# A change to a kernel

A Trainium2 kernel in raw Bass. Each change is traced through the code before it is run; then its result is given, and at the end why.

## The inputs

From the reference program:

~~~python
D_MODEL = 2048
BATCH = 1
SEQ = 256
DEPTH = 1
GRID_W = 64
MIX_WIDTH = D_MODEL
NA_WIDTH = D_MODEL // 4
NA_HEAD_DIM = 64
NA_HEADS = NA_WIDTH // NA_HEAD_DIM
NA_WIN_ROWS = 8
NA_WIN_COLS = 16
RW_WIDTH = 3 * D_MODEL // 8
RW_HEAD_DIM = 64
RW_HEADS = RW_WIDTH // RW_HEAD_DIM
DECAY_LORA = 64
ICLR_LORA = 64
GATE_LORA = 128
RET_WIDTH = MIX_WIDTH - NA_WIDTH - RW_WIDTH
RET_HEAD_DIM = 128
RET_HEADS = RET_WIDTH // RET_HEAD_DIM
RET_CHUNK = 128
NA_IN_COLS = 3 * NA_WIDTH
RW_IN_COLS = 3 * RW_WIDTH + 2 * DECAY_LORA + 2 * ICLR_LORA + GATE_LORA
RET_IN_COLS = 4 * RET_WIDTH
IN_COLS = NA_IN_COLS + RW_IN_COLS + RET_IN_COLS
D_FF = 4 * D_MODEL
NORM_EPS = 1e-6
LNX_EPS = 64e-5
kernel_name = 'hybrid_natten_rwkv7_retention_encoder'
_drawn_inputs = setup_inputs
def setup_inputs(seed: int = 0) -> dict:
    key = jax.random.key(seed)
    ks = jax.random.split(key, 24)
    f32 = jnp.float32
    def nrm(k, shape, scale):
        return jax.random.normal(k, shape, f32) * scale
    def gain(k, shape, base=1.0):
        return base + 0.05 * jax.random.normal(k, shape, f32)
    return {
        'x': nrm(ks[0], (BATCH, SEQ, D_MODEL), 1.0),
        'pre_mix_g': gain(ks[1], (DEPTH, D_MODEL)),
        'w_in': nrm(ks[2], (DEPTH, D_MODEL, IN_COLS), D_MODEL ** -0.5),
        'na_rpb': nrm(ks[3], (DEPTH, NA_HEADS, 2 * NA_WIN_ROWS - 1, 2 * NA_WIN_COLS - 1), 0.5),
        'rw_mu_prev': jax.random.uniform(ks[4], (DEPTH, RW_IN_COLS), f32, 0.0, 0.5),
        'rw_mu_next': jax.random.uniform(ks[5], (DEPTH, RW_IN_COLS), f32, 0.0, 0.5),
        'rw_w0': jax.random.uniform(ks[6], (DEPTH, 2, RW_WIDTH), f32, -4.0, 1.0),
        'rw_w2': nrm(ks[7], (DEPTH, 2, DECAY_LORA, RW_WIDTH), 0.5 * DECAY_LORA ** -0.5),
        'rw_a0': nrm(ks[8], (DEPTH, 2, RW_WIDTH), 0.5),
        'rw_a2': nrm(ks[9], (DEPTH, 2, ICLR_LORA, RW_WIDTH), 0.5 * ICLR_LORA ** -0.5),
        'rw_k_k': gain(ks[10], (DEPTH, RW_WIDTH), 0.85),
        'rw_k_a': gain(ks[11], (DEPTH, RW_WIDTH), 1.0),
        'rw_r_k': nrm(ks[12], (DEPTH, RW_HEADS, RW_HEAD_DIM), 0.1),
        'rw_g2': nrm(ks[13], (DEPTH, GATE_LORA, RW_WIDTH), GATE_LORA ** -0.5),
        'rw_lnx_g': gain(ks[14], (DEPTH, RW_WIDTH)),
        'rw_lnx_b': nrm(ks[15], (DEPTH, RW_WIDTH), 0.02),
        'w_out': nrm(ks[16], (DEPTH, MIX_WIDTH, D_MODEL), MIX_WIDTH ** -0.5),
        'post_mix_g': gain(ks[17], (DEPTH, D_MODEL)),
        'pre_mlp_g': gain(ks[18], (DEPTH, D_MODEL)),
        'w_up': nrm(ks[19], (DEPTH, D_MODEL, D_FF), D_MODEL ** -0.5),
        'w_down': nrm(ks[20], (DEPTH, D_FF, D_MODEL), D_FF ** -0.5),
        'post_mlp_g': gain(ks[21], (DEPTH, D_MODEL)),
    }
def setup_inputs(seed=0):
    import zlib
    import numpy as np
    out = dict(_drawn_inputs(seed))
    spreads = {}
    factors = {'rw_w2': 2.84, 'rw_k_k': 4.04, 'rw_lnx_b': 5.356}
    for name, (base, spread) in spreads.items():
        noise = np.random.default_rng([zlib.crc32(name.encode()), seed]).standard_normal(out[name].shape)
        drawn = base * np.exp(spread * noise) if base else spread * noise
        out[name] = __import__('jax').numpy.asarray(drawn.astype(out[name].dtype))
    for name, factor in factors.items():
        out[name] = (out[name] * factor).astype(out[name].dtype)
    return out
~~~

## The kernel

This version passes the check below. Parts that the changes do not touch are left out, as marked.

~~~python
from contextlib import ExitStack
import math
import numpy as np
import concourse.bass as bass
from concourse import mybir
ALU = mybir.AluOpType
ACT = mybir.ActivationFunctionType
F32 = mybir.dt.float32
F32R = mybir.dt.float32r
AX_X = mybir.AxisListType.X
ds = bass.ds
P = 128
T = 256
TT = T // P
D = 2048
KT = D // P
NA_W, RW_W, RET_W = D // 4, 3 * D // 8, 3 * D // 8
NA_HEADS, NA_HD = NA_W // 64, 64
GRID_W, ROWS, WIN = 64, T // 64, 16
NA_T, RW_CT, RET_CT = 3 * NA_W // P, RW_W // P, RET_W // P
RW_T = 3 * RW_CT + 3
RET_T = 4 * RET_CT
W_IN_T = NA_T + RW_T + RET_T
FF = 4 * D
FF_T = FF // P
C = 64
NC = T // C
LEVELS = [2, 4, 8, 16, 32]
EPS, LNX_EPS = 1e-6, 64e-5
DECAY = math.exp(-0.5)
UNIT = 2048
RAW = 4
OUT_FIRST = W_IN_T
UP_FIRST = OUT_FIRST + KT
DOWN_FIRST = UP_FIRST + FF_T
VEC = {}
# ... lines 37 to 41 left out
VEC_N = _at
CST = {}
# ... lines 44 to 48 left out
CST_N = _at
def constants():
    c = np.zeros((P, CST_N), np.float32)
    def put(name, a):
        c[:, CST[name][0]:CST[name][1]] = a.reshape(P, -1)
    put("ident", np.eye(P, dtype=np.float32))
    half = np.arange(P) // C
# ... lines 56 to 94 left out
def layer(nc, x, pre_mix_g, w_in, na_rpb, rw_mu_prev, rw_mu_next, rw_w0, rw_w2, rw_a0, rw_a2, rw_k_k, rw_k_a,
          rw_r_k, rw_g2, rw_lnx_g, rw_lnx_b, w_out, post_mix_g, pre_mlp_g, w_up, w_down, post_mlp_g,
          cst_d, decay_d, out):
    with ExitStack() as ctx:
        def sb(name, shape, dt=F32):
            return ctx.enter_context(nc.sbuf_tensor(name, shape, dt))
        def sem(name):
            return ctx.enter_context(nc.semaphore(name))
# ... lines 103 to 112 left out
        ARENA = 24640
        arena = sb("arena", [P, ARENA])
        psum = ctx.enter_context(nc.psum_tensor("psum", [P, 8, 512], F32))
        bank = [psum[:, b] for b in range(8)]
        scores = psum[:, 2:4].rearrange("p e (t k) -> p e t k", t=TT)
        def const(name):
            return cst[:, CST[name][0]:CST[name][1]]
        def vect(name):
            return vec[:, VEC[name][0]:VEC[name][1]]
# ... lines 122 to 127 left out
        def cut(at, *shape):
            n = int(np.prod(shape))
            assert at + n <= ARENA, (at, n)
            v = arena[:, at:at + n]
            names = "abcd"[:len(shape)]
            if len(shape) == 1:
                return v
            return v.rearrange(f"p ({' '.join(names)}) -> p {' '.join(names)}",
                               **{k: s for k, s in zip(names[1:], shape[1:])})
# ... lines 137 to 143 left out
        L = a0_ + 7680
# ... lines 145 to 160 left out
        zd = cut(L, 2 * NC, 2, C)
# ... lines 162 to 164 left out
        gs = cut(L + 3840, 2, C)
        state = cut(L + 3968, 2, C)
        state_dec = cut(L + 4096, 2, C)
        vst = cut(L + 4224, T)
        ar, bms, abd, bkt, uv, ec = [], [], [], [], [], []
        for q, (mem, at) in enumerate(((arena, L + 4480), (raw[:].rearrange("p r n -> p (r n)"), 0))):
            ar.append(mem[:, at:at + 1536].rearrange("p (d c n) -> p d c n", d=2, c=NC))
            bms.append(mem[:, at + 1536:at + 3584].rearrange("p (n t) -> p n t", t=P))
            abd.append(mem[:, at + 3584:at + 4608].rearrange("p (n t) -> p n t", t=P))
            bkt.append(mem[:, at + 4608:at + 5632].rearrange("p (e n k) -> p e n k", e=2, k=C))
            uv.append(mem[:, at + 5632:at + 6656].rearrange("p (n e v) -> p n e v", e=2, v=C))
            ec.append(small[:, 16 + 8 * q:24 + 8 * q].rearrange("p (d c) -> p d c", d=2))
        gate = cut(a0_, RW_CT, T)
        g2s = cut(a0_ + 3072, RW_W)
# ... lines 179 to 186 left out
        W_ = L + 6400
# ... lines 188 to 206 left out
        s = {n: sem(n) for n in (
# ... lines 208 to 212 left out
            "cum_ready", "exp_ready", "kb_ready", "bonus_in", "kd_scaled", "kd_summed", "pool_passed", "act_passed", "v_copied", "tilde_ready", "bm_done", "a_done",
            "bkt_done", "vb_done", "bm_ready", "a_ready", "bkt_ready", "vb_ready", "zd_ready", "t_done", "zt_ready", "p0_ready", "pe_passed",
            "p1_done", "v_part", "p1_ready", "q_done", "z_ready", "gy_done", "g_low", "g_high", "u_done", "u_low", "u_high",
            "s_done", "s_ready", "dec_ready", "y_done", "y_copied", "y_added", "rw_cleared",
            "ln_ms", "ln_root", "ln_ready", "gate_done", "gate_ready", "yt_done", "y_rw_ready",
            "bias_ready", "vna_done", "vna_ready", "k_copied", "q_ready", "sc_done", "mx_ready", "p_ready", "rinv_ready",
            "pt_done", "pt_ready", "o_done", "yq_ready", "yqt_done", "y_na_hi", "y_na_lo",
# ... lines 220 to 225 left out
        block = ctx.enter_context(nc.Block())
        def stream(eng, first, count, convert, drain=None):
            quads = count // 4
            convert(first, 0)
# ... lines 230 to 245 left out
        def raw_landed(eng, c, i):
            eng.wait_ge(raw_in[c % RAW], 16 * (i + c // RAW + 1))
        def link(eng, counter, name, ins):
            counter[0] += 1
            ins.then_inc(s[name], 1)
            eng.wait_ge(s[name], counter[0])
        def stand(eng, name, value, passed):
            eng.wait_ge(s[name], value)
            eng.sem_inc(s[passed], 1)
        def tile_of(view, i):
            return view[:, ds(i, 1), :].rearrange("p a t -> p (a t)")
        def rw_tiles(eng, prepare, level, chunk):
            def turn(t, p, first=False, last=False):
                if not last:
                    prepare(t, p)
                for n in range(len(LEVELS)):
                    pieces = chunk(t - 1, 1 - p, n) if not first and n < NC else None
                    if not last:
                        level(t, p, n, pieces)
                    elif pieces:
                        for piece in pieces:
                            piece()
            turn(0, 0, first=True)
            with eng.Fori(0, (RW_CT - 2) // 2) as i:
                turn(2 * i + 1, 1)
                turn(2 * i + 2, 0)
            turn(RW_CT - 1, 1)
            turn(RW_CT, 0, last=True)
        def chunks(view):
            return view.rearrange("p (c t) -> p c t", t=C)
        RW_PAIRS, NR_PAIRS, UP_PAIRS = (RW_T + 1) // 2, (NA_T + RET_T) // 2, FF_T // 2
        @block.sync
        def _(sp):
            sp.dma_start(x_in, x[0].rearrange("(t p) d -> p t d", p=P)).then_inc(s["x_in"], 16)
            sp.dma_start(cst[:], cst_d).then_inc(s["consts_in"], 16)
            for name, v in (("g1", pre_mix_g), ("g2", pre_mlp_g), ("mup", rw_mu_prev), ("mun", rw_mu_next),
# ... lines 282 to 285 left out
                sp.dma_start(vstage[a:b, :], v.rearrange("l (t p) -> (l t) p", p=P)).then_inc(s["vec_in"], 16)
            def fetch(c, i, src, wait=True):
                if wait:
                    sp.wait_ge(s["lo_done"], 4 * i + c - RAW + 1)
                dst = raw[:, c % RAW, :]
                if len(src.shape) == 3:
                    dst = dst.rearrange("p (k c) -> p k c", k=KT)
                sp.dma_start(dst, src).then_inc(raw_in[c % RAW], 16)
# ... lines 294 to 297 left out
            def columns(view, tile):
                return view[:, :, ds(tile * P, P)]
            def rows(view, tile):
                return view[:, ds(tile, 1), :].rearrange("p k c -> p (k c)")
            for n in range(RAW):
                fetch(n, 0, columns(w_in_v, NA_T + n), wait=False)
            with sp.Fori(0, (RW_T - 5) // 4) as i:
                for k in range(4):
# ... lines 306 to 344 left out
        def _(pool):
            step = [0]
            def nxt(ins):
                link(pool, step, "pool_step", ins)
# ... lines 349 to 352 left out
            pool.dma_start(a2s, rw_a2.rearrange("l d r c -> (l d r) c")).then_inc(s["lora_in"], 16)
            pool.wait_ge(s["lora_free"], 2 * RW_CT)
            pool.wait_ge(s["kk_ready"], 1)
            for q in range(2):
                pool.memset(abd[q], 0.0).then_inc(s["rw_cleared"], 1)
            def prepare(t, p):
                k_i = tile_of(zk, t)
                for d in range(2):
                    stand(pool, "kd_scaled", 2 * t + (d + 1), "pool_passed")
                    pool.tensor_tensor(kd[:, d], kd[:, d], k_i, ALU.mult).then_inc(s["pool_step"], 1)
                    if d == 1:
                        stand(pool, "tilde_ready", 2 * t + 1, "pool_passed")
                    pool.tensor_tensor(bn, tile_of(kkn, t), tile_of(rate[:, d], t), ALU.mult).then_inc(s["kb_ready"], 1)
                pool.wait_ge(s["pool_step"], 2 * t + 2)
                pool.tensor_tensor(tmp, kd[:, 0], kd[:, 1], ALU.add).then_inc(s["kd_summed"], 1)
                stand(pool, "vb_done", t, "pool_passed")
                pool.tensor_copy(vst, tile_of(zv, t)).then_inc(s["v_copied"], 1)
            def level(t, p, n, pieces):
                for piece in pieces or ():
                    piece()
            def chunk(b, q, n):
                def decay_state():
                    stand(pool, "s_ready", 3 * b + n, "pool_passed")
                    for d in range(2):
                        c = n if d == 0 else NC - 1 - n
                        last = pool.tensor_scalar(state_dec[:, d], state[:, d], ec[q][:, d, c:c + 1], None, ALU.mult)
                    last.then_inc(s["dec_ready"], 1)
                return [decay_state] if n in (1, 2) else []
            rw_tiles(pool, prepare, level, chunk)
# ... lines 382 to 385 left out
            for h in range(NA_HEADS):
                b_h = bias[:, h].rearrange("p t (r c) -> p (t r) c", c=GRID_W)
                pool.tensor_tensor(b_h, b_h, win, ALU.add).then_inc(s["bias_ready"], 1)
            pool.wait_ge(s["bank_free"], RW_PAIRS + NR_PAIRS)
            with pool.Fori(0, NA_T // 3) as i:
# ... lines 391 to 410 left out
        def _(dve):
            step = [0]
            def nxt(ins):
                link(dve, step, "dve_step", ins)
# ... lines 415 to 429 left out
            dve.tensor_scalar(small[:, 32:32 + RW_CT], vect("ka"), -1.0, 1.0, ALU.mult, ALU.add)
            dve.tensor_scalar(small[:, 48:48 + RW_CT], vect("kk"), -1.0, None, ALU.mult).then_inc(s["coef_ready"], 1)
            def split_h(gain):
                for k in range(KT):
                    dve.wait_ge(s["h_hi"], gain[1] + k + 1)
                    dve.scalar_tensor_tensor(act_lo[:, k], bank[2 + k % 6][:, 0:T], vect(gain[0])[:, k:k + 1],
                                             act_hi[:, k].bitcast(F32), ALU.mult, ALU.subtract).then_inc(s["h_lo"], 1)
            split_h(("g1", 0))
            def lo(c, i):
                dve.wait_ge(s["hi_done"], 4 * i + c + 1)
                if not (isinstance(i, int) and 4 * i + c < 2):
                    dve.wait_ge(s["gemm_done"], 4 * i + c - 1)
                dve.tensor_tensor(w_lo[:, c % 2], raw[:, c % RAW], w_hi[:, c % 2].bitcast(F32),
                                  ALU.subtract).then_inc(s["lo_done"], 1)
# ... lines 444 to 461 left out
            dve.tensor_tensor(kkn, kkn, kk_ss, ALU.mult).then_inc(s["kk_ready"], 1)
            dve.wait_ge(s["kk_ready"], 1)
            dve.wait_ge(s["lora_free"], 2 * RW_CT)
            dve.wait_ge(s["rw_cleared"], 2)
            def prepare(t, p):
                kk_i, r_i, v_i = tile_of(kkn, t), tile_of(zr, t), tile_of(zv, t)
                dve.wait_ge(s["z_ready"], 2 * t)
                for d in range(2):
                    s_i = tile_of(sig_w[:, d], t)
                    if d == 1:
                        dve.wait_ge(s["exp_ready"], 6 * t + 3)
                    dve.tensor_tensor_scan(cs, keep, s_i, 0.0, ALU.mult, ALU.add).then_inc(s["cum_ready"], 1)
                    dve.wait_ge(s["cum_ready"], 5 * t + (2 * d + 1))
                    if d == 0:
                        dve.tensor_tensor(ce, cs, s_i, ALU.subtract).then_inc(s["cum_ready"], 1)
                    else:
                        dve.tensor_tensor(chunks(ce), chunks(cs)[:, :, C - 1:C].broadcast_to([P, NC, C]), chunks(cs),
                                          ALU.subtract).then_inc(s["cum_ready"], 1)
                        dve.wait_ge(s["cum_ready"], 5 * t + 4)
                        dve.tensor_tensor(cs, ce, s_i, ALU.add).then_inc(s["cum_ready"], 1)
                    dve.wait_ge(s["exp_ready"], 6 * t + (3 * d + 3))
                    dve.wait_ge(s["kb_ready"], 2 * t + (d + 1))
                    last_t = C - 1 if d == 0 else 0
                    dve.tensor_copy(ec[p][:, d], chunks(e_inc)[:, :, last_t])
# ... lines 486 to 490 left out
                    dve.tensor_tensor(k_[:, :, C:2 * C], chunks(kd[:, d]), chunks(e_inv), ALU.mult)
                    dve.scalar_tensor_tensor(k_[C:P, :, 2 * C:3 * C], chunks(bn)[C:P], -1.0, chunks(e_inv)[C:P],
                                             ALU.mult, ALU.mult).then_inc(s["tilde_ready"], 1)
                dve.wait_ge(s["kd_summed"], t + 1)
                dve.scalar_tensor_tensor(tmp, tmp, vect("rk")[:, ds(t, 1)], r_i, ALU.mult, ALU.mult).then_inc(
                    s["bonus_in"], 1)
                for d in range(2):
# ... lines 498 to 505 left out
                for e in range(2):
                    h = slice(e * C, e * C + C)
                    for d in range(2):
                        last = dve.tensor_tensor(abd[p][h, d * NC:(d + 1) * NC, h], a_ps[h, d],
                                                 lower[h, d].unsqueeze(1).broadcast_to([C, NC, C]), ALU.mult)
                last.then_inc(s["a_ready"], 1)
                dve.wait_ge(s["bm_ready"], 4 * t + 4)
# ... lines 513 to 519 left out
                for d in range(2):
                    dve.wait_ge(s["p0_ready"], 2 * t + (d + 1))
                    dve.tensor_tensor(zd[:, d * NC:(d + 1) * NC], p1s[:, d * NC:(d + 1) * NC].unsqueeze(2).broadcast_to(
                        twice), eye.unsqueeze(1).unsqueeze(1).broadcast_to(twice), ALU.add).then_inc(s["zd_ready"], 1)
                dve.wait_ge(s["vb_done"], t + 1)
                uv_d = uv[p].rearrange("p (d c) e v -> p d c e v", d=2)
# ... lines 526 to 531 left out
            def level(t, p, n, pieces):
                for d in range(2):
                    half = slice(d * NC, (d + 1) * NC)
                    if pieces:
                        pieces[d]()
                    dve.wait_ge(s["p1_done"], 10 * t + (2 * n + d + 1))
                    dve.tensor_tensor(p1s[:, half], bank[4 + d][:, 0:T].rearrange("p (n t) -> p n t", t=C),
                                      off[:, n + 1].unsqueeze(1).broadcast_to([P, NC, C]),
                                      ALU.mult).then_inc(s["p1_ready"], 1)
                if pieces:
                    pieces[2]()
                for d in range(2):
                    half = slice(d * NC, (d + 1) * NC)
                    q_ps = bank[4 + d][:, T:2 * T].rearrange("p (n t) -> p n t", t=C)
                    dve.wait_ge(s["q_done"], 10 * t + (2 * n + d + 1))
                    if n < len(LEVELS) - 1:
                        dve.tensor_tensor(zd[:, half], q_ps.unsqueeze(2).broadcast_to(twice), zd[:, half],
                                          ALU.add).then_inc(s["zd_ready"], 1)
                    else:
                        for e in range(2):
                            h = slice(e * C, e * C + C)
                            last = dve.tensor_tensor(abd[p][h, half, h], q_ps[h], zd[h, half, 0], ALU.add)
                        last.then_inc(s["z_ready"], 1)
                if pieces:
                    pieces[3]()
            def chunk(b, q, n):
                gy = [bank[e][:, 0:2 * C].rearrange("p (d v) -> p d v", d=2) for e in range(2)]
                both = slice(n, 2 * NC - n, 2 * NC - 1 - 2 * n)
                def g():
                    dve.wait_ge(s["gy_done"], 4 * b + (n + 1))
                    dve.tensor_copy(gs[C:P], gy[1][C:P]).then_inc(s["g_high"], 1)
                def u():
                    dve.wait_ge(s["u_done"], 4 * b + (n + 1))
                    dve.tensor_copy(uv[q][C:P, both, 1], bank[3][C:P, 0:2 * C].rearrange("p (d v) -> p d v", d=2)).then_inc(
                        s["u_high"], 1)
                def new_state():
                    if n == NC - 1:
                        return
                    dve.wait_ge(s["s_done"], 3 * b + (n + 1))
                    if n:
                        dve.wait_ge(s["dec_ready"], 2 * b + n)
                    for d in range(2):
                        c = n if d == 0 else NC - 1 - n
                        new = bank[3][:, d * C:(d + 1) * C]
                        if n == 0:
                            last = dve.tensor_scalar(state[:, d], new, ec[q][:, d, c:c + 1], None, ALU.mult)
                        else:
                            last = dve.scalar_tensor_tensor(state[:, d], new, ec[q][:, d, c:c + 1], state_dec[:, d],
                                                            ALU.mult, ALU.add)
                    last.then_inc(s["s_ready"], 1)
                def add_y():
                    if n < 2:
                        return
                    dve.wait_ge(s["y_done"], 4 * b + (n + 1))
                    dve.wait_ge(s["y_copied"], 2 * b + 2)
                    y_i = chunks(tile_of(zk, b))
                    order = slice(NC - 1 - n, n + 1, 2 * n - NC + 1)
                    dve.tensor_tensor(y_i[0:C, order], gy[1][0:C], y_i[0:C, order], ALU.add)
                    dve.tensor_tensor(y_i[C:P, order], gy[0][C:P], y_i[C:P, order], ALU.add).then_inc(s["y_added"], 1)
                return g, u, new_state, add_y
            rw_tiles(dve, prepare, level, chunk)
            dve.wait_ge(s["y_added"], 2 * RW_CT)
            y = zk.rearrange("p i (c v) -> p (i c) v", v=C)
            N = RW_CT * NC
# ... lines 596 to 696 left out
            def lo_down(c, i):
                lo(c, i)
                m = c - DOWN_FIRST
                dve.wait_ge(s["uhi_done"], 4 * i + m + 1)
                dve.tensor_tensor(u_lo[:, c % 2], u[:, ds(4 * i + m, 1), :].rearrange("p a t -> p (a t)"),
                                  u_hi[:, c % 2].bitcast(F32), ALU.subtract).then_inc(s["ulo_done"], 1)
# ... lines 703 to 714 left out
        def _(act):
            def norm_sums(src, junk_, sums, name, waits):
                for t in range(TT):
                    act.wait_ge(*waits(t))
                    act.activation(junk_[:, t], src[:, t], ACT.Square, accum_out=sums[:, t:t + 1]).then_inc(s[name], 1)
# ... lines 720 to 723 left out
            def split_h(gain):
                for k in range(KT):
                    act.wait_ge(s["xt_done"], gain[1] + k + 1)
                    act.activation(act_hi[:, k], bank[2 + k % 6][:, 0:T], ACT.Copy,
                                   scale=vect(gain[0])[:, k:k + 1]).then_inc(s["h_hi"], 1)
            split_h(("g1", 0))
            act.wait_ge(s["coef_ready"], 2)
            def hi(c, i):
                raw_landed(act, c, i)
                if not (isinstance(i, int) and 4 * i + c < 2):
                    act.wait_ge(s["gemm_done"], 4 * i + c - 1)
                act.activation(w_hi[:, c % 2], raw[:, c % RAW], ACT.Copy).then_inc(s["hi_done"], 1)
            def to_zs(k, i):
                n = 2 if not (isinstance(i, int) and 2 * i + k == RW_PAIRS - 1) else 1
                act.wait_ge(s["gemm_done"], 4 * i + 2 * k + n)
                act.wait_ge(s["pad_free"], 2 * i + k + 1)
                ps = bank[k % 2][:, 0:n * T]
                act.activation(zpad[:, k % 2, 0:n, 1:T + 1], ps.rearrange("p (a t) -> p a t", a=n), ACT.Copy)
                for j in range(n):
                    ct = 4 * i + 2 * k + j
                    last = act.activation(zs[:, ds(ct, 1), :].rearrange("p a t -> p (a t)"), ps[:, j * T:(j + 1) * T],
                                          ACT.Copy, scale=small[:, ds(ct + 64, 1)])
                last.then_inc(s["bank_free"], 1)
# ... lines 747 to 768 left out
                act.activation(kk_ss[:, 2 * n:2 * n + 2].rearrange("p a t -> p (a t)"), bank[2 + n], ACT.Sqrt).then_inc(
                    s["kk_root"], 1)
            act.wait_ge(s["kk_ready"], 1)
            def prepare(t, p):
                stand(act, "z_ready", 2 * t, "act_passed")
                for d in range(2):
                    act.activation(kd[:, d], tile_of(rate[:, d], t), ACT.Identity, bias=small[:, ds(t + 32, 1)],
                                   scale=vect("ka")[:, ds(t, 1)]).then_inc(s["kd_scaled"], 1)
                for d in range(2):
                    act.wait_ge(s["cum_ready"], 5 * t + (3 * d + 2))
                    if d == 1:
                        act.wait_ge(s["tilde_ready"], 2 * t + 1)
                    act.activation(e_inc, cs, ACT.Exp, scale=-DECAY).then_inc(s["exp_ready"], 1)
                    act.activation(e_exc, ce, ACT.Exp, scale=-DECAY).then_inc(s["exp_ready"], 1)
                    act.activation(e_inv, cs, ACT.Exp, scale=DECAY).then_inc(s["exp_ready"], 1)
                act.wait_ge(s["bkt_done"], t + 1)
                for e in range(2):
                    act.activation(bkt[p][:, e], bank[4 + e].rearrange("p (n k) -> p n k", k=C), ACT.Copy).then_inc(
                        s["bkt_ready"], 1)
            def level(t, p, n, pieces):
                for d in range(2):
                    if pieces:
                        pieces[d]()
                    t_ps = bank[6 + d].rearrange("p (n t) -> p n t", t=P)
                    act.wait_ge(s["t_done"], 10 * t + (2 * n + d + 1))
                    for e in range(2):
                        h = slice(e * C, e * C + C)
                        last = act.activation(zt[h, d * NC:(d + 1) * NC], t_ps[h, :, h], ACT.Copy)
                    last.then_inc(s["zt_ready"], 1)
                if pieces:
                    pieces[2]()
            def chunk(b, q, n):
                gy = [bank[e][:, 0:2 * C].rearrange("p (d v) -> p d v", d=2) for e in range(2)]
                both = slice(n, 2 * NC - n, 2 * NC - 1 - 2 * n)
                def g():
                    act.wait_ge(s["gy_done"], 4 * b + (n + 1))
                    act.activation(gs[0:C], gy[0][0:C], ACT.Copy).then_inc(s["g_low"], 1)
                def u():
                    act.wait_ge(s["u_done"], 4 * b + (n + 1))
                    act.activation(uv[q][0:C, both, 0], bank[3][0:C, 0:2 * C].rearrange("p (d v) -> p d v", d=2),
                                   ACT.Copy).then_inc(s["u_low"], 1)
                def y():
                    if n >= 2:
                        return
                    act.wait_ge(s["y_done"], 4 * b + (n + 1))
                    y_i = chunks(tile_of(zk, b))
                    order = slice(n, NC - n, NC - 1 - 2 * n)
                    act.activation(y_i[0:C, order], gy[1][0:C], ACT.Copy)
                    act.activation(y_i[C:P, order], gy[0][C:P], ACT.Copy).then_inc(s["y_copied"], 1)
                return g, u, y
            rw_tiles(act, prepare, level, chunk)
# ... lines 820 to 827 left out
            def to_znr(k, i):
                act.wait_ge(s["gemm_done"], 4 * i + (RW_T + 2 * k + 2))
                act.activation(znr[:, ds(4 * i + 2 * k, 2), :].rearrange("p a t -> p (a t)"), bank[(k + RW_PAIRS) % 2],
                               ACT.Copy).then_inc(s["bank_free"], 1)
# ... lines 832 to 875 left out
            def out_sums(k):
                act.wait_ge(s["gemm_done"], k)
                for t in range(TT):
                    act.activation(y_sb[:, t], psum[:, 4 * t:4 * t + 4].rearrange("p b n -> p (b n)"), ACT.Square,
                                   accum_out=small[:, 192 + t:193 + t]).then_inc(s["yss_done"], 1)
# ... lines 881 to 887 left out
            def to_relu(k, i):
                act.wait_ge(s["gemm_done"], 4 * i + (UP_FIRST + 2 * k + 2))
                act.wait_ge(s["relu_free"], 2 * i + k + 1)
                act.activation(relu_t[:, k % 2], bank[(k + RW_PAIRS + NR_PAIRS) % 2], ACT.Relu).then_inc(
                    s["bank_free"], 1)
            stream(act, UP_FIRST, FF_T, hi, to_relu)
            act.wait_ge(s["relu_free"], 2 + UP_PAIRS)
            def hi_down(c, i):
                hi(c, i)
                act.activation(u_hi[:, c % 2], u[:, ds(4 * i + (c - DOWN_FIRST), 1), :].rearrange("p a t -> p (a t)"),
                               ACT.Copy).then_inc(s["uhi_done"], 1)
# ... lines 899 to 903 left out
        def _(pe):
            def turned(src, first):
                for k in range(KT):
                    if k >= 6:
                        pe.wait_ge(s["h_lo"], first + k - 5)
                    for t in range(TT):
                        if k == 0:
                            pe.wait_ge(s["xn_ready"], TT * (first // KT) + t + 1)
                        last = pe.transpose(bank[2 + k % 6][:, t * P:(t + 1) * P], src[:, t, k * P:(k + 1) * P], ident)
                    last.then_inc(s["xt_done"], 1)
# ... lines 914 to 919 left out
            def split_ready(c, i):
                pe.wait_ge(s["hi_done"], 4 * i + c + 1)
                pe.wait_ge(s["lo_done"], 4 * i + c + 1)
            def columns(c, i, k, pairs, wait=True):
                split_ready(c, i)
                q = pairs + k // 2
                if k % 2 == 0 and wait:
                    pe.wait_ge(s["bank_free"], 2 * i + q - 1)
                dst = bank[q % 2][:, (k % 2) * T:(k % 2 + 1) * T]
# ... lines 929 to 935 left out
            for k in range(4):
                columns(k, 0, k, 0, wait=False)
            with pe.Fori(0, (RW_T - 5) // 4) as i:
                for k in range(4):
# ... lines 940 to 955 left out
            for n in range(3):
                pe.wait_ge(s["lora_free"], 7 + n)
                pe.matmul(bank[2 + n], ones, kk_sq[:, 2 * n:2 * n + 2].rearrange("p a t -> p (a t)"), start=True,
                          stop=True).then_inc(s["kk_summed"], 1)
            pe.wait_ge(s["kk_root"], 3)
            pe.wait_ge(s["bank_free"], RW_PAIRS)
            def prepare(t, p):
                for d in range(2):
                    pe.wait_ge(s["tilde_ready"], 2 * t + (d + 1))
                    for e in range(2):
                        h = slice(e * C, e * C + C)
                        for c in range(NC):
                            last = pe.matmul(bank[4 + 2 * d + e][:, c * P:(c + 1) * P], bk[h, d, c, e * C:e * C + P],
                                             ar[p][h, d, c, e * C:e * C + P], start=True, stop=True)
                    last.then_inc(s["bm_done"], 1)
                pe.wait_ge(s["vb_ready"], 3 * t)
                for d in range(2):
                    for c in range(NC):
                        for e in range(2):
                            h = slice(e * C, e * C + C)
                            last = pe.matmul(bank[2][h, (d * NC + c) * C:(d * NC + c + 1) * C], ar[p][h, d, c, 0:C],
                                             bk[h, d, c, 0:C], start=True, stop=True)
                last.then_inc(s["a_done"], 1)
                pe.wait_ge(s["bm_ready"], 4 * t + 2)
                for d in range(2):
                    for e in range(2):
                        h = slice(e * C, e * C + C)
                        for c in range(NC):
                            last = pe.transpose(bank[4 + e][:, (d * NC + c) * C:(d * NC + c + 1) * C],
                                                bk[h, d, c, e * C:e * C + P], ident[h, h])
                last.then_inc(s["bkt_done"], 1)
                pe.wait_ge(s["v_copied"], t + 1)
                pe.wait_ge(s["bonus_in"], t + 1)
                pe.wait_ge(s["a_ready"], t + 1)
                pe.matmul(bank[2][:, T:2 * T], ones, tmp, start=True, stop=True)
                for c in range(NC):
                    for e in range(2):
                        h, o = slice(e * C, e * C + C), slice((1 - e) * C, (2 - e) * C)
                        last = pe.matmul(bank[2][o, c * C:(c + 1) * C], vst[h, c * C:(c + 1) * C], ident[h, h],
                                         start=True, stop=True)
                last.then_inc(s["vb_done"], 1)
                pe.wait_ge(s["bkt_ready"], 2 * t + 2)
                pe.wait_ge(s["bm_ready"], 4 * t + 4)
            def level(t, p, n, pieces):
                for d in range(2):
                    if pieces:
                        pieces[d]()
                    pe.wait_ge(s["zd_ready"], 10 * t + (2 * n + d + 1))
                    for m in range(NC):
                        last = pe.transpose(bank[6 + d][:, m * P:(m + 1) * P],
                                            zd[:, d * NC + m].rearrange("p a t -> p (a t)"), ident)
                    last.then_inc(s["t_done"], 1)
                    for m in range(NC):
                        for e in range(2):
                            h = slice(e * C, e * C + C)
                            last = pe.matmul(bank[4 + d][h, m * C:(m + 1) * C], abd[p][h, d * NC + m, h],
                                             zd[h, d * NC + m, 0], start=True, stop=True)
                    last.then_inc(s["p1_done"], 1)
                if pieces:
                    pieces[2]()
                for d in range(2):
                    stand(pe, "p1_ready", 10 * t + (2 * n + d + 1), "pe_passed")
                    stand(pe, "zt_ready", 10 * t + (2 * n + d + 1), "pe_passed")
                    for m in range(NC):
                        for e in range(2):
                            h = slice(e * C, e * C + C)
                            last = pe.matmul(bank[4 + d][h, T + m * C:T + (m + 1) * C], zt[h, d * NC + m],
                                             p1s[h, d * NC + m], start=True, stop=True)
                    last.then_inc(s["q_done"], 1)
            def chunk(b, q, n):
                gy = [bank[e][:, 0:2 * C].rearrange("p (d v) -> p d v", d=2) for e in range(2)]
                cd = (n, NC - 1 - n)
                at = (0, 1) if n < 2 else (1, 0)
                def g():
                    if n in (0, 3):
                        pe.wait_ge(s["y_added"], 2 * b + n // 3)
                    else:
                        pe.wait_ge(s["y_copied"], 2 * b + n)
                    if n == 0:
                        pe.wait_ge(s["z_ready"], 2 * b + 2)
                    for d in range(2):
                        for e in range(2):
                            o = slice((1 - e) * C, (2 - e) * C)
                            last = pe.matmul(gy[e][:, at[d]], bms[q][o, (2 * d + e) * NC + cd[d]],
                                             uv[q][o, d * NC + cd[d], e], start=d == 0, stop=n == 0,
                                             skip_group_check=True)
                    if n:
                        last.then_inc(s["v_part"], 1)
                        pe.wait_ge(s["v_part"], 3 * b + n)
                        pe.wait_ge(s["s_ready"], 3 * b + n)
                        for d in range(2):
                            for e in range(2):
                                h = slice(e * C, e * C + C)
                                last = pe.matmul(gy[e][:, at[d]], ar[q][h, d, cd[d], e * C:e * C + P], state[h, d],
                                                 start=False, stop=True, skip_group_check=True)
                    last.then_inc(s["gy_done"], 1)
                def u():
                    pe.wait_ge(s["g_low"], 4 * b + (n + 1))
                    pe.wait_ge(s["g_high"], 4 * b + (n + 1))
                    for d in range(2):
                        last = pe.matmul(bank[3][:, d * C:(d + 1) * C], abd[q][:, d * NC + cd[d]], gs[:, at[d]],
                                         start=True, stop=True)
                    last.then_inc(s["u_done"], 1)
                def state_and_y():
                    pe.wait_ge(s["u_low"], 4 * b + (n + 1))
                    pe.wait_ge(s["u_high"], 4 * b + (n + 1))
                    if n < NC - 1:
                        for d in range(2):
                            for e in range(2):
                                last = pe.matmul(bank[3][e * C:(e + 1) * C, d * C:(d + 1) * C],
                                                 bkt[q][:, e, d * NC + cd[d]], uv[q][:, d * NC + cd[d], e],
                                                 start=True, stop=True)
                        last.then_inc(s["s_done"], 1)
                    for d in range(2):
                        for e in range(2):
                            h = slice(e * C, e * C + C)
                            last = pe.matmul(gy[e][:, at[d]], bms[q][h, (2 * d + e) * NC + cd[d]],
                                             uv[q][h, d * NC + cd[d], e], start=False, stop=True,
                                             skip_group_check=True)
                    last.then_inc(s["y_done"], 1)
                return g, u, state_and_y
            rw_tiles(pe, prepare, level, chunk)
# ... lines 1078 to 1173 left out
            def rows(c, i, lhs_hi, lhs_lo, first=False, final=False):
                split_ready(c, i)
                for t in range(TT):
                    h = slice(t * P, (t + 1) * P)
                    for lhs, w, a, z in ((lhs_hi, w_hi, first, False), (lhs_hi, w_lo, False, False),
                                         (lhs_lo, w_hi, False, final)):
                        for b in range(4):
                            last = pe.matmul(bank[4 * t + b], lhs[:, h], w[:, c % 2, b * 512:(b + 1) * 512],
                                             start=a, stop=z)
                last.then_inc(s["gemm_done"], 1)
# ... lines 1184 to 1192 left out
            def down(c, i, **ends):
                m = c - DOWN_FIRST
                pe.wait_ge(s["uhi_done"], 4 * i + m + 1)
                pe.wait_ge(s["ulo_done"], 4 * i + m + 1)
                rows(c, i, u_hi[:, c % 2], u_lo[:, c % 2], **ends)
# ... lines 1198 to 1203 left out
_INS = ("x", "pre_mix_g", "w_in", "na_rpb", "rw_mu_prev", "rw_mu_next", "rw_w0", "rw_w2", "rw_a0", "rw_a2", "rw_k_k",
        "rw_k_a", "rw_r_k", "rw_g2", "rw_lnx_g", "rw_lnx_b", "w_out", "post_mix_g", "pre_mlp_g", "w_up", "w_down",
        "post_mlp_g")
def kernel(**inputs):
    import concourse.bacc as bacc
    from concourse.bass_utils import run_bass_kernel_spmd
    nc = bacc.Bacc("TRN2", target_bir_lowering=False, num_devices=1)
    tables, decays = constants()
    arrays = {f"in_{n}": np.ascontiguousarray(inputs[n]) for n in _INS}
    arrays["in_tables"], arrays["in_decays"] = tables, decays
    args = [nc.dram_tensor(n, a.shape, mybir.dt.from_np(a.dtype), kind="ExternalInput").ap() for n, a in arrays.items()]
    args.append(nc.dram_tensor("out_x", (1, T, D), F32, kind="ExternalOutput").ap())
    layer(nc, *args)
    r = run_bass_kernel_spmd(nc, [arrays], core_ids=[0])
    return r.results[0]["out_x"]
~~~

## The check

Each version is built for the chip and then run in the instruction-level simulator with its race detector on. The run must end, and the outputs must be finite and agree with the reference within bounds. A version can fail by a data race, a semaphore race, a deadlock, NaN or inf, wrong values, a read of memory that it has not written, or a refusal by the build. The simulator fills memory that was never written with NaN and refuses most reads of bytes that still belong to an earlier tile.

## Change 1, to the kernel above

~~~diff
--- before.py
+++ after.py
@@ -166,13 +166,13 @@
         state = cut(L + 3968, 2, C)
         state_dec = cut(L + 4096, 2, C)
         vst = cut(L + 4224, T)
-        ar, bms, abd, bkt, uv, ec = [], [], [], [], [], []
+        ar, bms, az, bkt, uv, ec = [], [], [], [], [], []
         for q, (mem, at) in enumerate(((arena, L + 4480), (raw[:].rearrange("p r n -> p (r n)"), 0))):
             ar.append(mem[:, at:at + 1536].rearrange("p (d c n) -> p d c n", d=2, c=NC))
             bms.append(mem[:, at + 1536:at + 3584].rearrange("p (n t) -> p n t", t=P))
-            abd.append(mem[:, at + 3584:at + 4608].rearrange("p (n t) -> p n t", t=P))
-            bkt.append(mem[:, at + 4608:at + 5632].rearrange("p (e n k) -> p e n k", e=2, k=C))
-            uv.append(mem[:, at + 5632:at + 6656].rearrange("p (n e v) -> p n e v", e=2, v=C))
+            az.append(mem[:, at + 3584:at + 4096].rearrange("p (n t) -> p n t", t=C))
+            bkt.append(mem[:, at + 4096:at + 5120].rearrange("p (e n k) -> p e n k", e=2, k=C))
+            uv.append(mem[:, at + 5120:at + 6144].rearrange("p (n e v) -> p n e v", e=2, v=C))
             ec.append(small[:, 16 + 8 * q:24 + 8 * q].rearrange("p (d c) -> p d c", d=2))
         gate = cut(a0_, RW_CT, T)
         g2s = cut(a0_ + 3072, RW_W)
@@ -213,7 +213,7 @@
             "cum_ready", "exp_ready", "kb_ready", "bonus_in", "kd_scaled", "kd_summed", "pool_passed", "act_passed", "v_copied", "tilde_ready", "bm_done", "a_done",
             "bkt_done", "vb_done", "bm_ready", "a_ready", "bkt_ready", "vb_ready", "zd_ready", "t_done", "zt_ready", "p0_ready", "pe_passed",
             "p1_done", "v_part", "p1_ready", "q_done", "z_ready", "gy_done", "g_low", "g_high", "u_done", "u_low", "u_high",
-            "s_done", "s_ready", "dec_ready", "y_done", "y_copied", "y_added", "rw_cleared",
+            "s_done", "s_ready", "dec_ready", "y_done", "y_copied", "y_added",
             "ln_ms", "ln_root", "ln_ready", "gate_done", "gate_ready", "yt_done", "y_rw_ready",
             "bias_ready", "vna_done", "vna_ready", "k_copied", "q_ready", "sc_done", "mx_ready", "p_ready", "rinv_ready",
             "pt_done", "pt_ready", "o_done", "yq_ready", "yqt_done", "y_na_hi", "y_na_lo",
@@ -256,15 +256,15 @@
             return view[:, ds(i, 1), :].rearrange("p a t -> p (a t)")
         def rw_tiles(eng, prepare, level, chunk):
             def turn(t, p, first=False, last=False):
-                if not last:
-                    prepare(t, p)
+                pieces = [chunk(t - 1, 1 - p, n) for n in range(NC)] if not first else [None] * NC
+                if last:
+                    for n in range(NC):
+                        for piece in pieces[n]:
+                            piece()
+                    return
+                prepare(t, p, pieces[0], pieces[1])
                 for n in range(len(LEVELS)):
-                    pieces = chunk(t - 1, 1 - p, n) if not first and n < NC else None
-                    if not last:
-                        level(t, p, n, pieces)
-                    elif pieces:
-                        for piece in pieces:
-                            piece()
+                    level(t, p, n, pieces[2 + n] if n < NC - 2 else None)
             turn(0, 0, first=True)
             with eng.Fori(0, (RW_CT - 2) // 2) as i:
                 turn(2 * i + 1, 1)
@@ -353,9 +353,7 @@
             pool.dma_start(a2s, rw_a2.rearrange("l d r c -> (l d r) c")).then_inc(s["lora_in"], 16)
             pool.wait_ge(s["lora_free"], 2 * RW_CT)
             pool.wait_ge(s["kk_ready"], 1)
-            for q in range(2):
-                pool.memset(abd[q], 0.0).then_inc(s["rw_cleared"], 1)
-            def prepare(t, p):
+            def prepare(t, p, first, second):
                 k_i = tile_of(zk, t)
                 for d in range(2):
                     stand(pool, "kd_scaled", 2 * t + (d + 1), "pool_passed")
@@ -363,6 +361,8 @@
                     if d == 1:
                         stand(pool, "tilde_ready", 2 * t + 1, "pool_passed")
                     pool.tensor_tensor(bn, tile_of(kkn, t), tile_of(rate[:, d], t), ALU.mult).then_inc(s["kb_ready"], 1)
+                for piece in second or ():
+                    piece()
                 pool.wait_ge(s["pool_step"], 2 * t + 2)
                 pool.tensor_tensor(tmp, kd[:, 0], kd[:, 1], ALU.add).then_inc(s["kd_summed"], 1)
                 stand(pool, "vb_done", t, "pool_passed")
@@ -462,8 +462,7 @@
             dve.tensor_tensor(kkn, kkn, kk_ss, ALU.mult).then_inc(s["kk_ready"], 1)
             dve.wait_ge(s["kk_ready"], 1)
             dve.wait_ge(s["lora_free"], 2 * RW_CT)
-            dve.wait_ge(s["rw_cleared"], 2)
-            def prepare(t, p):
+            def prepare(t, p, first, second):
                 kk_i, r_i, v_i = tile_of(kkn, t), tile_of(zr, t), tile_of(zv, t)
                 dve.wait_ge(s["z_ready"], 2 * t)
                 for d in range(2):
@@ -479,6 +478,10 @@
                                           ALU.subtract).then_inc(s["cum_ready"], 1)
                         dve.wait_ge(s["cum_ready"], 5 * t + 4)
                         dve.tensor_tensor(cs, ce, s_i, ALU.add).then_inc(s["cum_ready"], 1)
+                    beside = (first, second)[d]
+                    if beside:
+                        beside[0]()
+                        beside[1]()
                     dve.wait_ge(s["exp_ready"], 6 * t + (3 * d + 3))
                     dve.wait_ge(s["kb_ready"], 2 * t + (d + 1))
                     last_t = C - 1 if d == 0 else 0
@@ -491,6 +494,8 @@
                     dve.tensor_tensor(k_[:, :, C:2 * C], chunks(kd[:, d]), chunks(e_inv), ALU.mult)
                     dve.scalar_tensor_tensor(k_[C:P, :, 2 * C:3 * C], chunks(bn)[C:P], -1.0, chunks(e_inv)[C:P],
                                              ALU.mult, ALU.mult).then_inc(s["tilde_ready"], 1)
+                    if beside:
+                        beside[2]()
                 dve.wait_ge(s["kd_summed"], t + 1)
                 dve.scalar_tensor_tensor(tmp, tmp, vect("rk")[:, ds(t, 1)], r_i, ALU.mult, ALU.mult).then_inc(
                     s["bonus_in"], 1)
@@ -506,7 +511,7 @@
                 for e in range(2):
                     h = slice(e * C, e * C + C)
                     for d in range(2):
-                        last = dve.tensor_tensor(abd[p][h, d * NC:(d + 1) * NC, h], a_ps[h, d],
+                        last = dve.tensor_tensor(az[p][h, d * NC:(d + 1) * NC], a_ps[h, d],
                                                  lower[h, d].unsqueeze(1).broadcast_to([C, NC, C]), ALU.mult)
                 last.then_inc(s["a_ready"], 1)
                 dve.wait_ge(s["bm_ready"], 4 * t + 4)
@@ -550,7 +555,7 @@
                     else:
                         for e in range(2):
                             h = slice(e * C, e * C + C)
-                            last = dve.tensor_tensor(abd[p][h, half, h], q_ps[h], zd[h, half, 0], ALU.add)
+                            last = dve.tensor_tensor(az[p][h, half], q_ps[h], zd[h, half, 0], ALU.add)
                         last.then_inc(s["z_ready"], 1)
                 if pieces:
                     pieces[3]()
@@ -769,7 +774,7 @@
                 act.activation(kk_ss[:, 2 * n:2 * n + 2].rearrange("p a t -> p (a t)"), bank[2 + n], ACT.Sqrt).then_inc(
                     s["kk_root"], 1)
             act.wait_ge(s["kk_ready"], 1)
-            def prepare(t, p):
+            def prepare(t, p, first, second):
                 stand(act, "z_ready", 2 * t, "act_passed")
                 for d in range(2):
                     act.activation(kd[:, d], tile_of(rate[:, d], t), ACT.Identity, bias=small[:, ds(t + 32, 1)],
@@ -781,6 +786,8 @@
                     act.activation(e_inc, cs, ACT.Exp, scale=-DECAY).then_inc(s["exp_ready"], 1)
                     act.activation(e_exc, ce, ACT.Exp, scale=-DECAY).then_inc(s["exp_ready"], 1)
                     act.activation(e_inv, cs, ACT.Exp, scale=DECAY).then_inc(s["exp_ready"], 1)
+                    for piece in (first, second)[d] or ():
+                        piece()
                 act.wait_ge(s["bkt_done"], t + 1)
                 for e in range(2):
                     act.activation(bkt[p][:, e], bank[4 + e].rearrange("p (n k) -> p n k", k=C), ACT.Copy).then_inc(
@@ -959,7 +966,9 @@
                           stop=True).then_inc(s["kk_summed"], 1)
             pe.wait_ge(s["kk_root"], 3)
             pe.wait_ge(s["bank_free"], RW_PAIRS)
-            def prepare(t, p):
+            def prepare(t, p, first, second):
+                for piece in first or ():
+                    piece()
                 for d in range(2):
                     pe.wait_ge(s["tilde_ready"], 2 * t + (d + 1))
                     for e in range(2):
@@ -968,6 +977,11 @@
                             last = pe.matmul(bank[4 + 2 * d + e][:, c * P:(c + 1) * P], bk[h, d, c, e * C:e * C + P],
                                              ar[p][h, d, c, e * C:e * C + P], start=True, stop=True)
                     last.then_inc(s["bm_done"], 1)
+                    if second and d == 0:
+                        second[0]()
+                        second[1]()
+                if second:
+                    second[2]()
                 pe.wait_ge(s["vb_ready"], 3 * t)
                 for d in range(2):
                     for c in range(NC):
@@ -1008,7 +1022,7 @@
                     for m in range(NC):
                         for e in range(2):
                             h = slice(e * C, e * C + C)
-                            last = pe.matmul(bank[4 + d][h, m * C:(m + 1) * C], abd[p][h, d * NC + m, h],
+                            last = pe.matmul(bank[4 + d][h, m * C:(m + 1) * C], az[p][h, d * NC + m],
                                              zd[h, d * NC + m, 0], start=True, stop=True)
                     last.then_inc(s["p1_done"], 1)
                 if pieces:
@@ -1035,26 +1049,28 @@
                         pe.wait_ge(s["z_ready"], 2 * b + 2)
                     for d in range(2):
                         for e in range(2):
-                            o = slice((1 - e) * C, (2 - e) * C)
-                            last = pe.matmul(gy[e][:, at[d]], bms[q][o, (2 * d + e) * NC + cd[d]],
-                                             uv[q][o, d * NC + cd[d], e], start=d == 0, stop=n == 0,
+                            h, o = slice(e * C, e * C + C), slice((1 - e) * C, (2 - e) * C)
+                            last = pe.matmul(gy[e][h, at[d]], bms[q][o, (2 * d + e) * NC + cd[d], h],
+                                             uv[q][o, d * NC + cd[d], e], start=True, stop=n == 0,
                                              skip_group_check=True)
                     if n:
                         last.then_inc(s["v_part"], 1)
-                        pe.wait_ge(s["v_part"], 3 * b + n)
                         pe.wait_ge(s["s_ready"], 3 * b + n)
+                        stand(pe, "v_part", 3 * b + n, "pe_passed")
                         for d in range(2):
                             for e in range(2):
                                 h = slice(e * C, e * C + C)
-                                last = pe.matmul(gy[e][:, at[d]], ar[q][h, d, cd[d], e * C:e * C + P], state[h, d],
+                                last = pe.matmul(gy[e][h, at[d]], ar[q][h, d, cd[d], 2 * e * C:2 * e * C + C], state[h, d],
                                                  start=False, stop=True, skip_group_check=True)
                     last.then_inc(s["gy_done"], 1)
                 def u():
                     pe.wait_ge(s["g_low"], 4 * b + (n + 1))
                     pe.wait_ge(s["g_high"], 4 * b + (n + 1))
                     for d in range(2):
-                        last = pe.matmul(bank[3][:, d * C:(d + 1) * C], abd[q][:, d * NC + cd[d]], gs[:, at[d]],
-                                         start=True, stop=True)
+                        for e in range(2):
+                            h = slice(e * C, e * C + C)
+                            last = pe.matmul(bank[3][h, d * C:(d + 1) * C], az[q][h, d * NC + cd[d]], gs[h, at[d]],
+                                             start=True, stop=True)
                     last.then_inc(s["u_done"], 1)
                 def state_and_y():
                     pe.wait_ge(s["u_low"], 4 * b + (n + 1))
@@ -1068,9 +1084,12 @@
                         last.then_inc(s["s_done"], 1)
                     for d in range(2):
                         for e in range(2):
-                            h = slice(e * C, e * C + C)
-                            last = pe.matmul(gy[e][:, at[d]], bms[q][h, (2 * d + e) * NC + cd[d]],
-                                             uv[q][h, d * NC + cd[d], e], start=False, stop=True,
+                            h, o = slice(e * C, e * C + C), slice((1 - e) * C, (2 - e) * C)
+                            if n:
+                                pe.matmul(gy[e][o, at[d]], ar[q][h, d, cd[d], C:2 * C], state[h, d], start=True,
+                                          stop=False, skip_group_check=True)
+                            last = pe.matmul(gy[e][o, at[d]], bms[q][:, (2 * d + e) * NC + cd[d], o],
+                                             uv[q][:, d * NC + cd[d], e], start=n == 0, stop=True,
                                              skip_group_check=True)
                     last.then_inc(s["y_done"], 1)
                 return g, u, state_and_y
~~~

### Trace

**1. Hunks, in order.**
- Buffers: `abd` (8×128 words) becomes `az` (8×64); `bkt` and `uv` move down 512 words.
- Semaphores: `rw_cleared` goes, with two Pool memsets and one DVE wait.
- `rw_tiles`: chunks 0 and 1 move into `prepare` as `first` and `second`; chunks 2 and 3 run in levels 0 and 1.
- Pool: `decay_state` of chunk 1 follows the second `kb_ready`.
- DVE: `beside` pieces 0 and 1 follow the cumulative sums, piece 2 follows `tilde_ready`; two writes go to `az`.
- ACT: pieces follow the three exponentials of each d.
- PE `prepare`: chunk 0 comes first, chunk 1 around the `bm` matmuls. `level` reads `az`.
- PE `chunk`: `g` writes only half h of banks 0 and 1; `u` splits into two 64-row products; `state_and_y` writes half o and now reads `state`.

**2. Buffers.** Does the smaller layout collide? Offsets are `ar` 0–1536, `bms` 1536–3584, `az` 3584–4096, `bkt` 4096–5120, `uv` 5120–6144. They are adjacent, and 6144 lies within `raw` (4×2048 = 8192 if UNIT is its row length; its declaration is left out). The old end was 6656, so no sum grows.

**3. The removed memset.** Old `u` contracted all 128 partitions of `abd`, so the off-diagonal blocks needed zeros. New `u` reads `az[q][h, d*NC+cd[d]]` with `gs[h, at[d]]`, one half only. Who writes those bytes? `az[p][h, d*NC:(d+1)*NC]` in `prepare` covers both halves and all eight blocks before `a_ready`, and `z_ready` overwrites them. The two waits directly in front of Pool's memset, `lora_free` and `kk_ready`, also stand on DVE directly. No uninitialised byte remains.

**4. Can the new interleaving deadlock? Turn t=1, b=0.** PE `g` of n=0 needs `y_added` 0 and `z_ready` 2, which turn 0 produced, and raises `gy_done` 1. ACT reaches its `first` after d=0's exponentials, which need `cum_ready` 5t+2 = 7. DVE raises that before `beside[0]`. `g_low` and `g_high` follow, PE raises `u_done`, both engines raise `u_low`/`u_high`, and PE raises `s_done` 1 and `y_done` 1 without needing `tilde_ready`. DVE then goes through `exp_ready`, `kb_ready` and `tilde_ready` 3 to `new_state`, raising `s_ready` 1.

PE passes `tilde_ready` 3, issues `bm` of d=0, then `g` of n=1: `y_copied` 1 from ACT, `s_ready` 1, `v_part` 1. Pool passes `tilde_ready` 3, raises `kb_ready` 4, then stands on `s_ready` 1 and raises `dec_ready` 1. ACT finishes d=1's exponentials before `second`. DVE's `new_state` of n=1 finds `s_done` 2 and `dec_ready` 1. No cycle appears. The middle turns repeat with b added, and the final turn runs all pieces in order without `prepare`.

**5. Shapes and slices of `g` and y.** Old `ar[..., e*C:e*C+P]` gave, for e=0, columns 0:64 to half h and 64:128 to o; for e=1, 64:128 to o and 128:192 to h. New `2*e*C:2*e*C+C` gives 0:64 and 128:192 for h, and `C:2*C` serves o. The y product over all 128 rows of `bms` joins the old V part (rows o) to the u part (rows h). The algebra agrees, and the operand partitions are legal.

**6. The start flags in `g`.** Old `start=d==0`; new `start=True` for both d. For n=1, e=0, with `at` = (0,1), the order is: d=0 writes bank 0, partitions 0–63, columns 0:64 with start; d=1 writes the same bank and quadrants, columns 64:128, with start. Does the second start touch the first group? The Trainium skill, under PSUM, states that `first_mm` clears the written bits of the whole 2 KiB bank over the written quadrants. The bits of columns 0:64 are therefore clear when `ar × state` for d=0 arrives with `start=False`, and it overwrites the V part. d=1's bits stand, so it adds.

For n=1, 2, 3 the d=0 half of `gs` thus loses its V term. This is finite and wrong, on every schedule. At n=0 nothing accumulates afterwards, so that chunk is right.

**7. The start flags in y.** For n≥1 each (d,e) pair runs start, then accumulate, before the next pair's start in that bank, so each group is closed when its bits are cleared; the data stays. This order is sound.

**8. The new read of `state` in `state_and_y`.** Who may write `state` meanwhile? PE, for n=1:

`last.then_inc(s["s_done"], 1)` on the bank 3 products, and only then `pe.matmul(gy[e][o, at[d]], ar[q][h, d, cd[d], C:2 * C], state[h, d], start=True, ...)`.

DVE's `new_state` for n=1 waits `s_done` 3b+2 and `dec_ready` 2b+1, then executes `dve.scalar_tensor_tensor(state[:, d], ...)`. `s_done` 3b+2 fires when the state products finish, before the four new reads of `state`. In the old code every read of `state` sat in `g`, before `gy_done` and so before `u_done` and `s_done`.

Does another wait order them? The read's completion shows only in `y_done` 4b+2, or in later increments on PE. DVE's waits before this write are `gy_done` 4b+2, `u_done` 4b+2, `exp_ready` 6t+6, `kb_ready` 2t+2, `s_done` and `dec_ready`. ACT raises `exp_ready` 6t+6 before its `second` pieces, hence before its `y` waits `y_done` 4b+2. Pool's `dec_ready` 2b+1 rests on `s_ready` 3b+1, which is earlier. None carries the read. The lines left out of `prepare` between `kb_ready` and `tilde_ready` precede the `s_done` wait; PE reaches this read only after its d=0 `bm` work, and nothing printed there signals the read's completion.

For n=2, in level 0, DVE waits `s_done` 3b+3 and `dec_ready` 2b+2, again ahead of the y reads. For n=0 PE reads no `state`, and `new_state` returns at n=3. The next b's n=0 write waits an `s_done` raised by later matmuls, and the skill's TensorE page states that matmuls complete in program order, so that write is ordered.

The finding is a write on DVE against a read on PE of the same SBUF bytes, unordered, at n=1 and n=2 of every head pair.

**9. Remaining places.** ACT and DVE read y from the o halves of banks 0 and 1, while `g` of n+1 waits `y_copied` or `y_added`. Reads of the h halves precede `u`, by `g_low`/`g_high`. Chunks use banks 0, 1 and 3, against 2 and 4–7 in the printed lines of `prepare`. The `stand` on `v_part` keeps the same threshold.

**10. Weighing.** Two faults stand. Step 6 changes values and would show at the final comparison. Step 8 is missing order whatever the timing, and the race detector meets it during the first overlapped turn, well before any comparison. The forecast is a data race on `state`, with wrong values as the second possibility.

Verdict before the run: it fails with a data race (chance of passing: 4 in 100).

### Result

The version failed with a data race.

~~~text
RaceCondition: Single-core race (core 0)
WRITE(arena) without proper synchronization with prior op READ(arena) which is PE instruction #1374, but this WRITE is only synchronized with PE instructions through #1373.
Prior Instruction I-4289 :  PE Matmult out=[dt.float32@psum_set+262144:[[4096, 64], [1, 64]]] in=[dt.float32@arena_set+17024:[[24640, 64], [1, 64]], dt.float32@arena_set+17792:[[24640, 64], [1, 64]]] start_tensor_calc=True stop_tensor_calc=False tile_size=(64, 64) tile_position=(0, 64) 
Current Instruction I-1125 : DVE TensorScalarPtr wait:S[dec_ready]>=R[DVE_tmp_1122] out=[dt.float32@arena_set+17024:[[24640, 128], [1, 64]]] in=[dt.float32@psum_set+1536:[[4096, 128], [1, 64]], dt.float32@small_set+17:[[256, 128], [1, 1]], dt.float32@arena_set+17152:[[24640, 128], [1, 64]]] op0=AluOpType.mult reverse0=False op1=AluOpType.add reverse1=False apply_transpose=False is_tensor_scalar_addr=False is_scalar_tensor_tensor=True is_tensor_tensor_scan=False negate_second_output=False 
~~~

## Trying a fix

Step 8: PE #1374 reads `state[h, 0]` (17024) with `ar` (17792: n=1, columns `C:2 * C`); DVE I-1125, `new_state`, writes 17024, ordered only through #1373. The write needs `y_done` first, at n=1 and n=2. Step 6's `start=True` in `g` also needs `d == 0`.

~~~diff
--- before.py
+++ after.py
@@ -576,4 +576,5 @@
                     if n:
                         dve.wait_ge(s["dec_ready"], 2 * b + n)
+                        dve.wait_ge(s["y_done"], 4 * b + (n + 1))
                     for d in range(2):
                         c = n if d == 0 else NC - 1 - n
@@ -1052,5 +1053,5 @@
                             h, o = slice(e * C, e * C + C), slice((1 - e) * C, (2 - e) * C)
                             last = pe.matmul(gy[e][h, at[d]], bms[q][o, (2 * d + e) * NC + cd[d], h],
-                                             uv[q][o, d * NC + cd[d], e], start=True, stop=n == 0,
+                                             uv[q][o, d * NC + cd[d], e], start=d == 0, stop=n == 0,
                                              skip_group_check=True)
                     if n:
~~~

`y_done` at 4b+n+1 follows every read of `state` in that chunk, and PE raises it in the same piece without needing the new state, so no cycle arises. With `start=d == 0` the second V product overwrites cleared columns and both halves keep their bits. The remaining risk is a second fault hidden behind the first: the 64-row then 128-row products into one bank in the y part, or a left-out line. A pass is likely. Chance of passing: 82 in 100.

The patched version passed the check.

The run confirms the two hunks together; neither was tested alone, and the patched version was not run on a chip. The patch cures both faults. It gives up DVE's overlap of the `state` write with the y products at n = 1 and n = 2; of that overlap, only the part after the last read of the bytes being written could have stayed. "follows every read of `state` in that chunk" is false: Pool's `decay_state` also reads it, and `dec_ready` orders that read.

## Why change 1 failed

An overwrite must be ordered after every read of the old data; its waits may cover the readers together, as `dec_ready` covers Pool's read and `y_done` covers PE's. Before the change, PE's `state` reads stood inside `g`, ahead of `gy_done`, and so ahead of `s_done`. The change added reads in `state_and_y` after `s_done`, which no wait of DVE's write covered. The rule comes from the code and the message. The chip is at risk too: the Trainium skill's architecture page calls unsynchronised access to the same memory a real hazard. A corrupted result is not run.

The trace in hindsight. Step 8 decided it. The message confirms the n = 1 pair; n = 2 follows from the code but is not run.

Step 8 has a false phrase: "every read of `state` sat in `g`". Pool's `decay_state` also read it, ordered by `dec_ready`; the phrase holds for PE only.

Step 6's lost V term stands by the `first_mm` rule given there; its wrong values are not run. The patched version lacks that fault, with `start=d == 0` in `g`. It keeps the y groups of step 7 as they were and passes. Step 4's freedom from deadlock is borne out for the patched version, which ran to the end with one wait more. Step 9's bank claim for `prepare` rested on printed lines only.

To carry over. When a change moves one engine's read of a buffer that another engine then overwrites, check that some wait before the next write, directly or through a chain of waits, can pass only once that read has completed; and when accumulation groups share a bank and quadrants, check each added start flag against the groups still open.
